# Two-layer network: gated state-space block, then gated differential attention with normalisation

A Trainium2 kernel in Tile, and a series of changes to it. Each change is traced through the code, then its result is given.

Layer 0 splits the scaled input into high and low parts `xh` and `xl`, projects it by `in_w` into u tiles (stored to `uds`) and z tiles (stored to `zds`), and runs a state-space block per 128 channels in the sequence given by `ORDER`. `glu` and `out0` then gate and project the result, with `R1` holding the reciprocal root mean square of each token. Layer 1 loops over 32 steps of head and query block: `scores` forms two softmaxes and combines them, `turn` transposes the result on TensorE, `mix` multiplies by the values and `head_norm` normalises and gates. The projections of the next head are spread over the steps by `PLAN`, and `final` applies the last normalisation and writes the output. Matrix products accumulate in PSUM from pools of few slots, and semaphores derived from the accesses of each tile order the engines and the DMAs.

## The inputs

The reference program's inputs, by name, type and shape:

~~~text
x: float32 [1, 1024, 1024]
a_norm_g: float32 [1, 1024]
a_in_w: float32 [1, 1024, 2048]
a_lambda_re: float32 [1, 64, 64]
a_lambda_im: float32 [1, 64, 64]
a_log_dt: float32 [1, 64]
a_b_re: float32 [1, 64, 64, 16]
a_b_im: float32 [1, 64, 64, 16]
a_c_re: float32 [1, 64, 16, 64]
a_c_im: float32 [1, 64, 16, 64]
a_d: float32 [1, 1024]
a_glu_w: float32 [1, 1024, 1024]
a_glu_b: float32 [1, 1024]
a_out_w: float32 [1, 1024, 1024]
kv_norm_g: float32 [1024]
kv_w: float32 [1024, 2048]
b_norm_g: float32 [1, 1024]
b_in_w: float32 [1, 1024, 2048]
b_lambda_q1: float32 [1, 64]
b_lambda_k1: float32 [1, 64]
b_lambda_q2: float32 [1, 64]
b_lambda_k2: float32 [1, 64]
b_subln_g: float32 [1, 128]
b_out_w: float32 [1, 1024, 1024]
final_norm_g: float32 [1024]
~~~

## The kernel

This version passes the check below. Parts that the changes do not touch are left out, as marked.

~~~python
import math
from contextlib import ExitStack
import concourse.bass as bass
import concourse.tile as tile
from concourse import mybir
from concourse.masks import make_identity
F32 = mybir.dt.float32
F32R = mybir.dt.float32r
BF16 = mybir.dt.bfloat16
I32 = mybir.dt.int32
AF = mybir.ActivationFunctionType
ALU = mybir.AluOpType
AX = mybir.AxisListType
PSUM = bass.MemoryType.PSUM
DRAM = bass.MemoryType.DRAM
P = 128
SEQ = 1024
D = 1024
KT = D // P
T = 8
NC_ = SEQ // T
NORM_EPS = 1e-6
SUBLN_EPS = 1e-5
LAM_INIT = 0.8 - 0.6 * math.exp(-0.3 * 1)
NH = 8
PLAN = ("", "k", "q", "gv")
DESCENDING = (1, 3, 5, 7)
YQ = 1
PIECES = ((512, 256), (0, 256), (256, 256), (768, 256))
EARLY, LATE = slice(0, 512), slice(512, SEQ)
NEG = -1e30
ORDER = ("t0 c0 u1 t1 u2 a0 c1 o0 t2 u3 a1 c2 o1 t3 u4 a2 c3 o2 t4 u5 a3 c4 o3 t5 u6 a4 c5 o4 t6 u7 a5 c6 o5 t7 a6 c7 o6 a7 "
         "o7").split()
SMALL = {}
_o = 0
# ... lines 36 to 39 left out
CUTS = (0, SMALL["d"][0], SMALL["glub"][0], SMALL["gkv"][0], _o)
def rd(ap):
    return ap.bitcast(F32)
class Trunk:
    def __init__(self, tc, I, out):
        self.tc, self.nc, self.I, self.out = tc, tc.nc, I, out
    def poly(self, out, x, coef):
        nc = self.nc
        nc.vector.tensor_scalar(out, x, coef[0], None, op0=ALU.mult)
        for c in coef[1:]:
            nc.vector.scalar_tensor_tensor(out, out, c, x, op0=ALU.add, op1=ALU.mult)
    def exp_acc(self, sp, out, x, n, tag):
        nc = self.nc
        MAGIC = 12582912.0
        t = [sp.tile([P, n], F32, name=f"{tag}{i}") for i in range(4)]
        xc, kf, r, p = t
        ki = sp.tile([P, n], I32, name=f"{tag}i")
# ... lines 57 to 71 left out
    def reduced(self, q, r, ang):
        V = self.nc.vector
        MAGIC = 12582912.0
# ... lines 75 to 85 left out
    def phasors(self, sp, out, ang, n):
        V = self.nc.vector
        MAGIC = 12582912.0
        W = 8 * n
        q1 = sp.tile([P, n], F32, name="scq")
        th, q, r, z, s, c, m = (sp.tile([P, W], F32, name=f"sc{i}") for i in range(7))
# ... lines 92 to 116 left out
        V.tensor_sub(co, co, t)
    def cmul(self, orr, oi, ar, ai, br, bi, t1, t2, eng=None):
        e = eng or self.nc.vector
        e.tensor_mul(t1, ar, br)
        e.tensor_mul(t2, ai, bi)
        e.tensor_sub(orr, t1, t2)
        e.tensor_mul(t1, ar, bi)
        e.tensor_mul(t2, ai, br)
        e.tensor_add(oi, t1, t2)
    def in_order(self, made):
        for a, b in zip(made, made[1:]):
            self.tc.add_manual_dep(b.ins, a.ins.name, mybir.DependencyInfo(
                mybir.DependencyClass.NoSync, mybir.DependencyReason.DATA), reason="in_order")
    def mm3(self, ps, wh, wl, xh, xl, first, last):
        mm = self.nc.tensor.matmul
        mm(ps, wh, xh, start=first, stop=False)
        mm(ps, wh, xl, start=False, stop=False)
        mm(ps, wl, xh, start=False, stop=last)
    def consts(self, cp):
        nc, I = self.nc, self.I
        self.small = cp.tile([P, CUTS[4] - CUTS[3]], F32, name="small")
        self.ident = cp.tile([P, P], F32, name="ident")
        self.small1 = cp.tile([P, 8], F32, name="small1")
        self.ones, self.mhalf = self.small1[:, 3:4], self.small1[:, 4:5]
        nc.vector.memset(self.ones, 1.0)
        self.onesr = cp.tile([P, 1], F32R, name="onesr")
        nc.scalar.copy(self.onesr, self.ones)
        self.tri = cp.tile([P, SEQ], BF16, name="tri")
        self.rcol = cp.tile([P, KT], F32, name="rcol")
        nc.vector.memset(self.mhalf, -0.5)
        nc.vector.memset(self.small1[:, 5:6], NORM_EPS)
        self.gq = cp.tile([P, KT], F32, name="gq")
    def load_consts(self):
        for n in ("ident", "tri"):
            self.nc.sync.dma_start(getattr(self, n), self.I[n])
        self.smalls = {}
        self.load_small(3, self.small)
    def load_small(self, i, t):
        self.smalls[i] = t
        self.nc.sync.dma_start(t, self.I["small"][:, CUTS[i]:CUTS[i + 1]])
    def sm(self, name):
        a, b = SMALL[name]
        i = next(i for i in range(4) if b <= CUTS[i + 1])
        return self.smalls[i][:, a - CUTS[i]:b - CUTS[i]]
    def ssm_setup(self, sp, tp):
        nc, I = self.nc, self.I
        V, S = nc.vector, nc.scalar
        n = 32
        tiles = lambda ap: ap.rearrange("p (t j) h -> p t (j h)", t=KT)
        C3 = self.C3 = sp.tile([P, KT, 3, 64], F32, name="C3")
        B3 = self.B3 = sp.tile([P, KT, 3, 64], F32, name="B3")
        bm = tp.tile([P, 2, n, 16], F32, name="bm")
# ... lines 169 to 173 left out
        self.delta = sp.tile([P, 16], F32, name="delta")
        nc.sync.dma_start(self.delta, I["delta"])
        tl = lambda nm: tp.tile([P, n], F32, name=nm)
        x, ex = (tp.tile([P, n + 2], F32, name=nm) for nm in ("ex0", "ex1"))
        S.copy(x[:, 0:n], self.sm("ldt"))
        lt, lv = tp.tile([P, 64], F32, name="lt"), self.sm("lam")
# ... lines 180 to 188 left out
        PH = tp.tile([P, 2, 8, n], F32, name="PH")
# ... lines 190 to 193 left out
        PW = tp.tile([P, 2, 9, n], F32, name="PW")
# ... lines 195 to 197 left out
        big = tp.tile([P, 2, 1024], F32, name="big")
# ... lines 199 to 203 left out
        D = self.D = sp.tile([P, 4, KT, 2, 32], F32, name="D")
# ... lines 205 to 232 left out
        m8 = self.m8 = sp.tile([P, n], F32, name="m8")
# ... lines 234 to 236 left out
        EE = big.rearrange("p r (s n w) -> p r s n w", s=2, w=16)
# ... lines 238 to 241 left out
        e1, e2 = (tp.tile([P, 2 * n, 4], F32, name=f"es{i}") for i in range(2))
# ... lines 243 to 251 left out
        ES3 = self.ES3 = sp.tile([P, KT, 3, 64], F32, name="ES3")
        ET4 = self.ET4 = sp.tile([P, KT, 4, 32], F32, name="ET4")
# ... lines 254 to 258 left out
    def product(self, tb, out, x0, x1, y0, y1, over):
        V = self.nc.vector
        t1, t2 = (tb.tile([P, 8, P], F32, name=f"w{i}").rearrange("p q (a b) -> p q a b", b=over) for i in range(2))
        for o, x, y in ((t1, x0, y0), (t2, x1, y1)):
            V.tensor_mul(o, x, y)
        V.tensor_add(out.rearrange("p q (a b) -> p q a b", b=over), t1, t2)
    def powers(self, b, tb, out, X, first, second, d):
        xv = lambda s: X[:, b, s:s + 2, :].rearrange("p r (j h) -> p (r j) h", h=16).unsqueeze(3).broadcast_to(
            [P, 8, 16, T])
        yv = lambda s: self.D[:, s, b].rearrange("p r (j k) -> p (r j) k", k=T).unsqueeze(2).broadcast_to(
            [P, 8, 16, T])
        self.product(tb, out.rearrange("p r j x -> p (r j) x"), xv(first), xv(second), yv(d), yv(d + 1), T)
    def ssm_in(self, b, sb, tb, ps):
        nc = self.nc
        t = {}
        bt = tb.tile([P, 2, 4, P], F32, name="bt")
        self.powers(b, tb, bt, self.B3, 1, 0, 2)
        bT = t["bT"] = sb.tile([P, 2, 4, P], F32, name="bT")
        for i in range(2):
            pt = ps.tile([P, 512], F32, name="ps")
# ... lines 279 to 281 left out
        E = t["E"] = sb.tile([P, 2, 4, NC_], F32, name="E")
# ... lines 283 to 288 left out
    def ssm_tables(self, b, t, sb, tb, ps, kd):
        nc = self.nc
        V, G, S = nc.vector, nc.gpsimd, nc.scalar
        M = t["M"] = tb.tile([P, 4, NC_], F32, name="M")
        G.memset(M[:, :, 0:1], 0.0)
        S.copy(M[:, :, 1:], self.m8[:, 4 * b:4 * b + 4].unsqueeze(2).broadcast_to([P, 4, NC_ - 1]))
        ca = t["ca"] = sb.tile([P, 2, 4, P], F32, name="ca")
        self.powers(b, tb, ca, self.C3, 0, 1, 0)
        bd = tb.tile([P, 3, 4, 32], F32, name="bd")
# ... lines 298 to 301 left out
        pk = ps.tile([P, 512], F32, name="ps")
# ... lines 303 to 313 left out
        kb = tb.tile([P, P], F32, name="kb")
# ... lines 315 to 321 left out
        kdt = kd.tile([8, P, P], F32, name="kd")
        nc.sync.dma_start(kdt.rearrange("g (h s) x -> (g h) s x", s=T), ks)
        toep = t["toep"] = sb.tile([P, 8, P], F32, name="toep")
        nc.sync.dma_start(toep, kdt.rearrange("g p x -> p g x"))
    def ssm_apply(self, b, t, sb, tb, ps, ud):
        nc = self.nc
        V, G = nc.vector, nc.gpsimd
        ug = sb.tile([P, 8, NC_], F32, name="ug")
        nc.sync.dma_start(ug, ud.rearrange("g p c -> p g c"))
        pb = ps.tile([P, 2, 512], F32, name="pb")
# ... lines 332 to 334 left out
        E = t["E"]
        v = sb.tile([P, 2, 4, NC_], F32, name="v")
        vs = tb.tile([P, 2, 4, NC_], F32, name="vs")
        w1, w2 = (tb.tile([P, 2, 4, NC_], F32, name=f"w{i}") for i in range(2))
# ... lines 339 to 347 left out
        X = v
# ... lines 349 to 356 left out
    def ssm_out(self, b, t, tb, ps, yd):
        nc = self.nc
        S = nc.scalar
        ug, X = t["ug"], t["X"]
        yb = tb.tile([P, 8, NC_], F32, name="yb")
        py = [ps.tile([P, 512], F32, name="ps") for q in range(2)]
# ... lines 363 to 378 left out
    def act(self, name):
        return self.ax.tile([P, SEQ], F32R, name=name, tag="act")
    def layer0(self, dbg=None):
        tc, nc, I = self.tc, self.nc, self.I
        V, G, S = nc.vector, nc.gpsimd, nc.scalar
        dr = self.dr
        ps = self.ps
        xh = [self.act(f"xh{k}") for k in range(KT)]
        xl = [self.act(f"xl{k}") for k in range(KT)]
        uds = [dr.tile([8, P, NC_], F32, name="ud") for _ in range(KT)]
        yds = [dr.tile([8, P, NC_], F32, name="yd") for _ in range(KT)]
        udv = [u.rearrange("g (h s) c -> (g h) (s c)", s=T) for u in uds]
        zds = [dr.tile([P, SEQ], F32, name="zd") for _ in range(KT)]
        pool = lambda es, n, b: es.enter_context(tc.tile_pool(name=n, bufs=b, reuse_waits="tile"))
        self.R1 = self.rp.enter_context(tc.tile_pool(name="r1", bufs=1, side="right", reuse_waits="tile")).tile(
            [P, SEQ], F32, name="R1")
        with ExitStack() as es:
            sp, ev = pool(es, "ssm", 1), pool(es, "ev", 2)
            stp = ExitStack()
            tp = pool(stp, "stp", 1)
            R = self.R1
            pcr = self.ps3.tile([P, 2, 512], F32, name="pb")
            sqs = []
            ga = tp.tile([P, KT], F32, name="ga")
            nc.sync.dma_start(ga, I["ga"])
            def prep_x(k, cuts):
                raw = tp.tile([P, SEQ], F32, name="xraw", bufs=3)
                g = ga[:, k:k + 1]
                for c in cuts:
                    nc.sync.dma_start(raw[:, c], I["xT"][k * P:(k + 1) * P, c])
                    S.activation(xh[k][:, c], raw[:, c], AF.Copy, scale=g)
                    V.scalar_tensor_tensor(xl[k][:, c], raw[:, c], g, rd(xh[k][:, c]), op0=ALU.mult,
                                           op1=ALU.subtract)
                sqs.append(tp.tile([P, SEQ], F32, name="rt0" if k else "ssum", bufs=2 if k else 1))
                S.activation(sqs[k], raw, AF.Square)
                if k:
                    V.tensor_add(sqs[0], sqs[0], sqs[k])
            def evac(m, pt):
                for h in range(2):
                    hs = slice(h * 512, h * 512 + 512)
                    o = ev.tile([P, 512], F32, name="evo")
                    if m < KT:
                        V.tensor_mul(o, pt[h], R[:, hs])
                        nc.sync.dma_start(udv[m][:, hs], o)
                    else:
                        S.copy(o, pt[h])
                        nc.scalar.dma_start(zds[m - KT][:, hs], o)
            pt0 = [[(ps if m < 2 else self.ps2).tile([P, 512], F32, name="ps") for h in range(2)] for m in range(3)]
            fst = ExitStack()
            fp = pool(fst, "first", 1)
            fw = []
            for k in range(KT):
                raw = fp.tile([P, 3 * P], F32, name="fw", bufs=3)
                hi = fp.tile([P, 3 * P], F32R, name=f"fh{k}")
                lo = fp.tile([P, 3 * P], F32R, name=f"fl{k}")
                nc.sync.dma_start(raw, I["in_w"][k * P:(k + 1) * P, D:D + 3 * P])
                S.copy(hi, raw)
                V.tensor_sub(lo, raw, rd(hi))
                prep_x(k, (slice(0, 512), slice(512, SEQ)) if k == 0 else (slice(0, SEQ),))
                if k == 0:
                    self.load_consts()
                    for i, pl in enumerate((tp, sp)):
                        self.load_small(i, pl.tile([P, CUTS[i + 1] - CUTS[i]], F32, name=f"small{i}"))
                fw.append((hi, lo))
            def first_z(k):
                for m in range(3):
                    ms = slice(m * P, (m + 1) * P)
                    self.mm_tile((fw[k][0][:, ms], fw[k][1][:, ms]), pt0[m], xh, xl, k)
            for k in range(KT):
                first_z(k)
            fst.close()
            for m in range(3):
                evac(KT + m, pt0[m])
            for q in range(KT):
                nc.tensor.matmul(pcr[:, 1, q:q + 1], sqs[0][:, q * P:(q + 1) * P], self.ones, start=True, stop=True)
            S.activation(self.rcol, pcr[:, 1, 0:KT], AF.Identity, bias=self.small1[:, 5:6], scale=1.0 / D)
            G.tensor_tensor(self.rcol, self.rcol, self.mhalf.broadcast_to([P, KT]), op=ALU.pow)
            self.norm_rows([pcr[:, q // 4, q % 4 * P:(q % 4 + 1) * P] for q in range(KT)], self.rcol)
            S.copy(R, pcr.rearrange("p h c -> p (h c)"))
            self.dense(I["in_w"], (0,), xh, xl, ps, evac)
            self.ssm_setup(sp, tp)
            V.memset(self.small1[:, 2:3], SUBLN_EPS)
            V.tensor_scalar(self.small1[:, 0:1], self.sm("subln"), 1.0 - LAM_INIT, None, op0=ALU.mult)
            V.tensor_scalar(self.gq, self.sm("gb"), 0.125, None, op0=ALU.mult)
            stp.close()
            yst = ExitStack()
            yq = yst.enter_context(tc.tile_pool(name="yq", bufs=YQ, side="right", reuse_waits="tile"))
            sb, tb = pool(es, "ssb", 2), pool(es, "sst", 1)
            self.ks = tb.tile([P, T, P], F32, name="ks")
            G.memset(self.ks, 0.0)
            psb = self.ps3
            t = {}
            ops = {
                "t": lambda b: t.update({b: self.ssm_in(b, sb, tb, self.ps2)}),
                "c": lambda b: self.ssm_tables(b, t[b], sb, tb, self.ps2, dr),
                "u": lambda b: self.dense(I["in_w"], (b,), xh, xl, ps, evac),
                "a": lambda b: self.ssm_apply(b, t[b], sb, tb, psb, uds[b]),
                "o": lambda b: self.ssm_out(b, t[b], tb, self.ps2, yds[b]),
            }
            for x in ORDER:
                ops[x[0]](int(x[1]))
            self.yraw = []
            for k in range(YQ):
                self.yraw.append(yq.tile([P, SEQ], F32, name="yq"))
                self.load_y(yds, k, self.yraw[k])
            self.dense(I["in_w"], range(11, 16), xh, xl, ps, evac)
        with ExitStack() as es:
            cd, cd1, yp = pool(es, "cd", 2), pool(es, "cd1", 1), pool(es, "y2p", 1)
            self.glu(yp, cd, ps, yds, zds)
            yst.close()
            self.out0(cd, cd1, ps)
        if dbg is not None and "y" in dbg:
            for b in range(KT):
                nc.sync.dma_start(dbg["y"][b], yds[b])
                nc.sync.dma_start(dbg["z"][b * P:(b + 1) * P], zds[b])
                nc.sync.dma_start(dbg["u"][b * P:(b + 1) * P], uds[b])
    def mm_tile(self, w, pt, xh, xl, k):
        for h in range(2):
            hs = slice(h * 512, h * 512 + 512)
            self.mm3(pt[h], w[0], w[1], xh[k][:, hs], xl[k][:, hs], k == 0, k == KT - 1)
    def dense(self, src, tiles, xh, xl, ps, done, gain=None, first=0):
        begun = []
        for m in tiles[:first]:
            wh, wl = self.load_m(src, 0, KT, m * P, P, gain)
            begun.append((m, wh, wl, [ps.tile([P, 512], F32, name="ps") for h in range(2)]))
        for ks in (range(KT - 1), (KT - 1,)):
            for m, wh, wl, pt in begun:
                for k in ks:
                    self.mm_tile((wh[:, k, :], wl[:, k, :]), pt, xh, xl, k)
        for m, wh, wl, pt in begun:
            done(m, pt)
        for m in tiles[first:]:
            wh, wl = self.load_m(src, 0, KT, m * P, P, gain)
            pt = [ps.tile([P, 512], F32, name="ps") for h in range(2)]
            for k in range(KT):
                self.mm_tile((wh[:, k, :], wl[:, k, :]), pt, xh, xl, k)
            done(m, pt)
    def load_y(self, yds, k, raw):
        self.nc.sync.dma_start(raw, yds[k].rearrange("g (h t) c -> (g h) (t c)", t=T))
    def glu(self, yp, cd, ps, yds, zds):
        nc, I = self.nc, self.I
        V, G, S = nc.vector, nc.gpsimd, nc.scalar
        yh, yl = [], []
        for k in range(KT):
            if k < YQ:
                raw = self.yraw[k]
            else:
                raw = cd.tile([P, SEQ], F32, name="yr", tag=("ya", "sg", "z")[k % 3])
                self.load_y(yds, k, raw)
            yh.append(self.act(f"yh{k}"))
            yl.append(self.act(f"yl{k}"))
            S.copy(yh[k], raw)
            V.tensor_sub(yl[k], raw, rd(yh[k]))
        self.y2h = [yp.tile([P, SEQ], F32R, name=f"y2h{k}") for k in range(KT)]
        self.y2l = [yp.tile([P, SEQ], F32R, name=f"y2l{k}") for k in range(KT)]
        self.load_small(2, yp.tile([P, KT], F32, name="glub"))
        def done(m, pt):
            z = cd.tile([P, SEQ], F32, name="z")
            nc.sync.dma_start(z, zds[m])
            sg = cd.tile([P, SEQ], F32, name="sg")
            a = cd.tile([P, SEQ], F32, name="ya")
            self.load_y(yds, m, a)
            G.tensor_mul(z, z, self.R1)
            G.tensor_mul(a, a, z)
            S.activation(z, z, AF.Sigmoid)
            for h in range(2):
                hs = slice(h * 512, h * 512 + 512)
                S.activation(sg[:, hs], pt[h], AF.Sigmoid, bias=self.sm("glub")[:, m:m + 1])
            V.tensor_mul(sg, sg, z)
            V.tensor_mul(sg, sg, a)
            S.copy(self.y2h[m], sg)
            V.tensor_sub(self.y2l[m], sg, rd(self.y2h[m]))
        self.dense(I["glu_w"], range(8), yh, yl, ps, done, first=2)
    def out0(self, cd, cd1, ps):
        nc, I = self.nc, self.I
        V, G, S = nc.vector, nc.gpsimd, nc.scalar
        ssum = cd1.tile([P, SEQ], F32, name="ssum2")
        self.h1h, self.h1l, self.h1d = [], [], []
        def done(m, pt):
            x = cd.tile([P, SEQ], F32, name="z")
            nc.sync.dma_start(x, I["xT"][m * P:(m + 1) * P, :])
            h1 = cd.tile([P, SEQ], F32, name="sg")
            hv = h1.rearrange("p (c s) -> p s c", s=T)
            for h in range(2):
                V.tensor_add(hv[:, 4 * h:4 * h + 4, :], pt[h].rearrange("p (s c) -> p s c", s=4),
                             x.rearrange("p (s c) -> p s c", s=T)[:, 4 * h:4 * h + 4, :])
            self.h1d.append(self.dr.tile([P, SEQ], F32, name="h1d"))
            nc.sync.dma_start(self.h1d[m], h1)
            self.h1h.append(self.act(f"h1h{m}"))
            self.h1l.append(self.act(f"h1l{m}"))
            S.copy(self.h1h[m], h1)
            V.tensor_sub(self.h1l[m], h1, rd(self.h1h[m]))
            if m == 0:
                S.activation(ssum, h1, AF.Square)
            else:
                sq = cd.tile([P, SEQ], F32, name="ya")
                S.activation(sq, h1, AF.Square)
                (V if m == KT - 1 else G).tensor_add(ssum, ssum, sq)
        self.tc.keep_in_program_order(S.preload_act_table_set("natural_log_exp_and_others"))
        self.dense(I["out_w"], range(8), self.y2h, self.y2l, ps, done)
        self.row_norm(self.ps2, ssum, self.R1, self.rcol)
    def row_norm(self, ps, ssum, R, rc):
        nc = self.nc
        n = R.shape[-1] // P
        pc = ps.tile([P, 512], F32, name="ps")
        for t in range(n):
            nc.tensor.matmul(pc[:, t:t + 1], ssum[:, t * P:(t + 1) * P], self.ones, start=True, stop=True)
        self.norm_col(pc[:, 0:n], rc[:, 0:n])
        for h in range(0, n, 4):
            w = min(4, n - h)
            pr = ps.tile([P, 512], F32, name="ps")
            self.norm_rows([pr[:, t * P:(t + 1) * P] for t in range(w)], rc[:, h:h + w])
            nc.scalar.copy(R[:, h * P:(h + w) * P], pr[:, 0:w * P])
    def norm_col(self, sums, rc):
        nc = self.nc
        nc.vector.tensor_scalar(rc, sums, 1.0 / D, NORM_EPS, op0=ALU.mult, op1=ALU.add)
        nc.gpsimd.tensor_tensor(rc, rc, self.mhalf.broadcast_to([P, rc.shape[-1]]), op=ALU.pow)
    def norm_rows(self, out, rc):
        for t, o in enumerate(out):
            self.nc.tensor.matmul(o, rc[:, t:t + 1].broadcast_to([P, P]), self.ident, start=True, stop=True)
    def gate(self, h, zg):
        nc = self.nc
        V, G, S = nc.vector, nc.gpsimd, nc.scalar
        for hs, pt in self.project(self.I["b_in_w"], D + h * P, self.sm("gb")):
            z = self.tq.tile([P, 512], F32, name="z", tag="xr", bufs=3)
            e = self.tq.tile([P, 512], F32, name="ze", bufs=1)
            V.tensor_mul(z, pt, self.R1[:, hs])
            V.tensor_scalar(e, z, -80.0, None, op0=ALU.max)
            S.activation(e, e, AF.Exp, scale=-1.0)
            S.activation(e, e, AF.Ln, bias=1.0)
            S.activation(e, e, AF.Exp, scale=-1.0)
            V.scalar_tensor_tensor(z, z, self.small1[:, 0:1], e, op0=ALU.mult, op1=ALU.mult)
            nc.sync.dma_start(zg[:, hs], z)
    def project(self, src, col, gain, xh=None, xl=None, nk=KT, halves=(0, 1), early=False, w=None):
        xh, xl = xh or self.h1h, xl or self.h1l
        if w is None:
            wh, wl = self.load_m(src, 0, nk, col, P, gain)
            w = [(wh[:, k, :], wl[:, k, :]) for k in range(nk)]
        for q in halves:
            hs = slice(q * 512, q * 512 + 512)
            pt = self.pst.tile([P, 512], F32, name="t") if early else self.psm.tile([P, 512], F32, name="pm")
            for k in range(nk):
                self.mm3(pt, *w[k], xh[k][:, hs], xl[k][:, hs], k == 0, k == nk - 1)
            yield hs, pt
    def load_early(self, src, col, gain):
        nc = self.nc
        raw = self.wp.tile([P, KT, P], F32, name="mraw", bufs=self.wraw)
        nc.sync.dma_start(raw, src[:, col:col + P].rearrange("(k p) n -> p k n", p=P))
        w = []
        for k in range(0, KT, 4):
            hi, lo = (self.pp.tile([P, 4, P], F32R, name=n) for n in ("ph", "pl"))
            self.split(hi, lo, raw[:, k:k + 4], gain[:, k:k + 4])
            w += [(hi[:, j, :], lo[:, j, :]) for j in range(4)]
        return w
    def split(self, hi, lo, raw, gain):
        for k in range(raw.shape[1]):
            g = gain[:, k:k + 1]
            self.nc.scalar.activation(hi[:, k, :], raw[:, k, :], AF.Copy, scale=g)
            self.nc.vector.scalar_tensor_tensor(lo[:, k, :], raw[:, k, :], g, rd(hi[:, k, :]), op0=ALU.mult,
                                                op1=ALU.subtract)
    def load_m(self, src, k0, nk, col, n, gain=None, slots=None):
        nc = self.nc
        pool, names = slots or (self.wp, ("mhi", "mlo"))
        hi, lo = (pool.tile([P, nk, n], F32R, name=x) for x in names)
        raw = self.wp.tile([P, nk, n], F32, name="mraw", bufs=self.wraw)
        nc.sync.dma_start(raw, src[k0 * P:(k0 + nk) * P, col:col + n].rearrange("(k p) n -> p k n", p=P))
        if gain is not None:
            self.split(hi, lo, raw, gain[:, k0:k0 + nk])
            return hi, lo
        nc.scalar.copy(hi, raw)
        nc.vector.tensor_sub(lo, raw, rd(hi))
        return hi, lo
    def project_kq(self, h, src, gain, kind, w=None):
        nc = self.nc
        V, G, S = nc.vector, nc.gpsimd, nc.scalar
        lo, hi = slice(0, 64), slice(64, 128)
        out = []
        if kind == "k":
            out = [self.st.tile([P, SEQ], F32R, name=f"k{i}") for i in range(2)]
        for i, (hs, pt) in enumerate(self.project(src, h * P, gain, early=h == 0 and kind == "q", w=w)):
            xr = self.tq.tile([P, 512], F32, name="xr", bufs=3)
            xe = self.tq.tile([P, 512], F32, name="ze", bufs=1)
            xs = self.xs[i]
            S.copy(xe, pt)
            V.tensor_mul(xr, pt, self.RC[:, hs])
            for o in (0, 64):
                for a, b in ((o, o + 32), (o + 32, o)):
                    nc.sync.dma_start(xs[a:a + 8], xe[b:b + 8])
            G.tensor_mul(xs, xs, self.RS[:, hs])
            V.tensor_add(xr, xr, xs)
            if kind == "k":
                A, B = (t[:, hs] for t in out)
                S.copy(A[lo], xr[lo])
                S.copy(B[hi], xr[hi])
                V.tensor_sub(A[hi], xr[lo], rd(A[lo]))
                V.tensor_sub(B[lo], xr[hi], rd(B[hi]))
                continue
            A, B = (self.qp.tile([P, 512], F32R, name=f"q{i}") for i in range(2))
            Z, Y = self.padded[i]
# ... lines 678 to 685 left out
    def load_v(self, hp):
        return [self.load_m(self.I["kv_w"], 4 * i, 4, 1024 + hp * 256, 256, self.sm("gkv")) for i in range(2)]
    def project_v(self, hp, w=None):
        nc = self.nc
        V, G, S = nc.vector, nc.gpsimd, nc.scalar
        w = w or self.load_v(hp)
        vh = [self.vp.tile([P, KT, P], F32R, name="vh") for _ in range(2)]
        vl = [self.vp.tile([P, KT, P], F32R, name="vl") for _ in range(2)]
        for t2 in range(4):
            pt = self.pst.tile([P, 512], F32, name="t") if hp == 0 and t2 >= 2 else self.psm.tile([P, 512], F32, name="pm")
# ... lines 696 to 712 left out
    def scores(self, ks, qs, qb):
        nc = self.nc
        V, G, S = nc.vector, nc.gpsimd, nc.scalar
        mm = nc.tensor.matmul
        out = []
        for i in (2 * qb, 2 * qb + 1):
            L = (i + 1) * P
            nb = 1 if L <= 512 else 2
            w = L // nb
            q2 = qs[i // 4]
            qt = slice(i % 4 * P, (i % 4 + 1) * P)
            e = []
            tiny = self.tiny.tile([P, 8], F32, name="tiny")
            nmx, sm, rr, rho = (tiny[:, a:b] for a, b in ((0, 2), (2, 4), (4, 6), (6, 7)))
            sps = [self.pss.tile([P, 2, 512], F32, name="s") for m in range(2)]
            for c in range(nb):
                cs = slice(c * w, (c + 1) * w)
                for m in range(2):
                    mm(sps[m][:, c, :w], q2[m][:, qt], ks[m][:, cs], start=True, stop=False)
                    mm(sps[m][:, c, :w], q2[2 + m][:, qt], ks[m][:, cs], start=False, stop=True)
            for m in range(2):
                sp = sps[m]
                em = self.ep.tile([P, SEQ - P * (1 - i % 2) * (1 - m)], F32, name=f"e{m}{i % 2 if m == 0 else 0}", bufs=2 - m)
                blocks = lambda t: t.rearrange("p (b x) -> p b x", b=nb)
                V.tensor_tensor_reduce(out=blocks(em[:, :L]), in0=sp[:, 0:nb, :w], in1=blocks(self.tri[:, SEQ - L:]),
                                       scale=-1.0, scalar=3e38, op0=ALU.add, op1=ALU.min, accum_out=nmx[:, m:m + 1])
                S.activation(em[:, :L], em[:, :L], AF.Exp, bias=nmx[:, m:m + 1], scale=-1.0,
                             accum_out=sm[:, m:m + 1])
                e.append(em)
                V.reciprocal(rr[:, m:m + 1], sm[:, m:m + 1])
                if m == 0:
                    S.activation(em[:, :L], em[:, :L], AF.Copy, scale=rr[:, 0:1])
            V.tensor_mul(rho, rr[:, 1:2], self.small1[:, 1:2])
            p = e[0]
            V.scalar_tensor_tensor(p[:, :L], e[1][:, :L], rho, p[:, :L], op0=ALU.mult, op1=ALU.add)
            out.append(p)
        return out
    def turn(self, p, qb):
        nc = self.nc
        V, S = nc.vector, nc.scalar
        out = []
        for j2 in range(qb + 1):
            tp = self.pst.tile([P, 2, 2, P], F32, name="t")
            ph = self.pp.tile([P, 2, 2, P], F32R, name="ph")
            pl = self.pp.tile([P, 2, 2, P], F32R, name="pl")
            full = j2 < qb
            for jj in range(2):
                for ii in range(2):
                    if full or jj == 0 or ii == 1:
                        j = 2 * j2 + jj
                        nc.tensor.transpose(tp[:, jj, ii, :], p[ii][:, j * P:(j + 1) * P], self.ident)
            for jj, ii in ([(slice(0, 2), slice(0, 2))] if full else [(0, slice(0, 2)), (1, slice(1, 2))]):
                S.copy(ph[:, jj, ii, :], tp[:, jj, ii, :])
                V.tensor_sub(pl[:, jj, ii, :], tp[:, jj, ii, :], rd(ph[:, jj, ii, :]))
            out.append((ph, pl))
        return out
    def mix(self, pt, v, qb):
        mm = self.nc.tensor.matmul
        o = self.pst.tile([P, 512], F32, name="t")
# ... lines 772 to 779 left out
        ob = self.op.tile([P, 256], F32, name="ob")
        sq = self.op.tile([P, 256], F32, name="sq", bufs=1)
        sh, sl = (self.op.tile([P, 256], F32R, name=f"sq{x}", bufs=1) for x in "hl")
# ... lines 783 to 787 left out
    def head_norm(self, ob, sq, sh, sl, zg, dst, qb):
        nc = self.nc
        V, S = nc.vector, nc.scalar
        ss = self.pst.tile([P, 512], F32, name="t")
        nc.tensor.matmul(ss[:, 0:256], self.onesr.broadcast_to([P, P]), sh, start=True, stop=False)
        nc.tensor.matmul(ss[:, 0:256], self.onesr.broadcast_to([P, P]), sl, start=False, stop=True)
        S.activation(sq, ss[:, 0:256], AF.Ln, bias=self.small1[:, 2:3], scale=1.0 / P)
        S.activation(sq, sq, AF.Exp, scale=-0.5)
        qs = slice(qb * 256, qb * 256 + 256)
        zt = self.op.tile([P, 256], F32, name="zt", bufs=1)
        nc.sync.dma_start(zt, zg[:, qs])
        nc.gpsimd.tensor_mul(ob, ob, zt)
        nc.gpsimd.tensor_mul(ob, ob, sq)
        if len(dst) == 1:
            nc.sync.dma_start(dst[0][:, qs], ob)
        else:
            S.copy(dst[0][:, qs], ob)
            V.tensor_sub(dst[1][:, qs], ob, rd(dst[0][:, qs]))
    def layer1(self, dbg=None):
        tc, nc, I = self.tc, self.nc, self.I
        V, G, S = nc.vector, nc.gpsimd, nc.scalar
        zg = [self.dr.tile([P, SEQ], F32, name="zg") for _ in range(NH)]
        og = [self.dr.tile([P, SEQ], F32, name="og") for _ in range(NH)]
        self.close_mm()
        with ExitStack() as es:
            pool = lambda n, b, **k: es.enter_context(tc.tile_pool(name=n, bufs=b, reuse_waits="tile", **k))
            rp = self.rp.enter_context(tc.tile_pool(name="rope", bufs=1, reuse_waits="tile"))
            self.RC = rp.tile([P, SEQ], F32, name="RC")
            self.RS = rp.tile([P, SEQ], F32, name="RS")
            self.xs = [rp.tile([P, 512], F32, name=f"xs{i}") for i in range(2)]
# ... lines 818 to 825 left out
            self.vp = self.rp.enter_context(tc.tile_pool(name="vp", bufs=3, reuse_waits="tile"))
            self.tq, self.st, self.qp = pool("tq", 2), pool("st", 2), pool("qp", 2)
            zp = pool("zp", 1)
            self.padded = [[zp.tile([P, 512], F32R, name=f"z{i}{j}") for j in range(2)] for i in range(2)]
            for z in self.padded:
                for x in z:
                    G.memset(x.bitcast(F32), 0.0)
            self.ep, self.pp, self.op, self.tiny = pool("ep", 2), pool("pp", 4), pool("op", 2), pool("tiny", 4)
            self.pst, self.pss = pool("pst", 2, space=PSUM), pool("pss", 2, space=PSUM)
            self.psm = self.rp.enter_context(tc.tile_pool(name="psm", bufs=2, space=PSUM, side="right",
                                                          reuse_waits="tile"))
            vs, kq = {}, {}
            units = {
                "k": lambda h: kq.setdefault(h, []).append(self.project_kq(h, I["kv_w"], self.sm("gkv"), "k")),
                "q": lambda h: kq[h].append(self.project_kq(h, I["b_in_w"], self.gq, "q")),
                "v": lambda h: vs.update(zip((h, h + 1), self.project_v(h // 2))) if h % 2 == 0 else None,
                "g": lambda h: self.gate(h, zg[h]),
            }
            wv = self.load_v(0)
            wk = self.load_early(I["kv_w"], 0, self.sm("gkv"))
            vs.update(zip((0, 1), self.project_v(0, wv)))
            kq[0] = [self.project_kq(0, I["kv_w"], None, "k", wk)]
            units["q"](0)
            steps = [(h, 3 - qb if h in DESCENDING else qb) for h in range(NH) for qb in range(4)]
            nxt = self.scores(*kq[0], steps[0][1])
            self.gate(0, zg[0])
            norm = None
            for n, (h, qb) in enumerate(steps):
                cur = nxt
# ... lines 855 to 857 left out
                if h + 1 < NH:
                    for u in PLAN[n % 4]:
                        units[u](h + 1)
                pt = self.turn(cur, qb)
                if norm:
                    self.head_norm(*norm)
                if (h, n % 4) == (NH - 1, 0):
                    oh, ol = ([self.act(f"{x}{k}") for k in range(KT)] for x in ("oh", "ol"))
                    for k in range(NH - 1):
                        self.gated(og[k], EARLY, oh[k], ol[k])
                dst = (og[h],) if h < NH - 1 else (oh[h], ol[h])
                norm = (*self.mix(pt, vs[h], qb), zg[h], dst, qb)
            self.head_norm(*norm)
            parts = self.out1(og, oh, ol)
        self.final(oh, ol, *parts)
        self.rp.close()
    def gated(self, og, hs, oh, ol):
        nc = self.nc
        raw = self.tq.tile([P, 512], F32, name="fr", tag="xr", bufs=3)
        nc.sync.dma_start(raw, og[:, hs])
        nc.scalar.copy(oh[:, hs], raw)
        nc.vector.tensor_sub(ol[:, hs], raw, rd(oh[:, hs]))
    def out1(self, og, oh, ol):
# ... lines 881 to 889 left out
        held = [self.psm.tile([P, 512], F32, name="pm") for _ in w]
# ... lines 891 to 895 left out
    def final(self, oh, ol, early, w, held):
        tc, nc, I = self.tc, self.nc, self.I
        V, G, S = nc.vector, nc.gpsimd, nc.scalar
        with ExitStack() as es:
            pool = lambda n, b, **k: es.enter_context(tc.tile_pool(name=n, bufs=b, reuse_waits="tile", **k))
# ... lines 901 to 908 left out
            for c0, n in PIECES:
                cs = slice(c0, c0 + n)
                ssum = op.tile([P, 512], F32, name="ssum3")[:, 0:n]
                h2, pairs = [], []
                part, last = c0 < 512, c0 == PIECES[-1][0]
                for m in range(KT):
# ... lines 915 to 917 left out
                    else:
                        pt = ps.tile([P, 512], F32, name="pf")[:, 0:n]
# ... lines 920 to 925 left out
                    else:
                        if m % 2 == 0:
                            pair = hp.tile([P, 2, n], F32, name="h2")
                            pairs.append(pair)
                        t = pair[:, m % 2, :]
                        h1 = fe.tile([P, n], F32, name=f"fh{n}")
# ... lines 932 to 935 left out
                    else:
                        sq = fe.tile([P, 512], F32, name="fsq")[:, 0:n]
# ... lines 938 to 943 left out
                R2 = op.tile([P, 512], F32, name="R2")[:, 0:n]
                if last:
                    pr = ps2.tile([P, 512], F32, name="ps")[:, 0:n]
# ... lines 947 to 956 left out
    def scale_out(self, h2, pairs, R, cs):
        nc = self.nc
        for m in range(KT):
            if m % 2:
                nc.gpsimd.tensor_mul(h2[m], h2[m], R)
            else:
                nc.vector.scalar_tensor_tensor(h2[m], h2[m], self.sm("gf")[:, m:m + 1], R, op0=ALU.mult, op1=ALU.mult)
            if not pairs:
                nc.sync.dma_start(self.out[m * P:(m + 1) * P, cs], h2[m])
            elif m % 2:
                nc.sync.dma_start(self.out[(m - 1) * P:(m + 1) * P, cs].rearrange("(a p) n -> p a n", p=P),
                                  pairs[m // 2])
    def open_mm(self):
        es = self.mm_stack = ExitStack()
        pool = lambda n, b, **k: es.enter_context(self.tc.tile_pool(name=n, bufs=b, reuse_waits="tile", **k))
        self.ps, self.ps2 = pool("ps", 4, space=PSUM), pool("ps2", 2, space=PSUM)
        self.ps3 = pool("ps3", 1, space=PSUM)
    def close_mm(self):
        self.mm_stack.close()
    def run(self, dbg=None):
        tc, nc = self.tc, self.nc
        with tc.tile_pool(name="const", bufs=1) as cp, tc.tile_pool(name="dr", bufs=8, space=DRAM) as dr, \
             tc.tile_pool(name="actx", bufs=16) as ax:
            self.dr, self.ax, self.rp = dr, ax, ExitStack()
            self.wp, self.wraw = self.rp.enter_context(tc.tile_pool(name="wp", bufs=2, reuse_waits="tile")), 1
# ... lines 982 to 1030 left out
def kernel(**inputs):
# ... lines 1032 to 1036 left out
    ins = {n: nc.dram_tensor("in_" + n, a.shape, mybir.dt.from_np(a.dtype), kind="ExternalInput").ap()
           for n, a in arrays.items()}
    out = nc.dram_tensor("outT", (D, SEQ), F32, kind="ExternalOutput").ap()
# ... lines 1040 to 1044 left out
~~~

## The check

Each version is built for the chip and then run in the instruction-level simulator with its race detector on. The run must end, and the outputs must be finite and agree with the reference within bounds. A version can fail by a data race (a PSUM bank conflict among them), a semaphore race, a deadlock, NaN or inf, wrong values, a read of memory that it has not written, or a refusal by the build. The simulator fills memory that was never written with NaN and refuses most reads of bytes that still belong to an earlier tile. Tile gives a tile its slot at its first write; tiles of one tag take their slots in the order in which the code first writes them, while other ready work may be reordered; a deadlock over slots is found when the kernel is built.

## Change 1, to the kernel above

~~~diff
--- before.py
+++ after.py
@@ -422,7 +422,7 @@
                         nc.sync.dma_start(udv[m][:, hs], o)
                     else:
                         S.copy(o, pt[h])
-                        nc.scalar.dma_start(zds[m - KT][:, hs], o)
+                        nc.sync.dma_start(zds[m - KT][:, hs], o)
             pt0 = [[(ps if m < 2 else self.ps2).tile([P, 512], F32, name="ps") for h in range(2)] for m in range(3)]
             fst = ExitStack()
             fp = pool(fst, "first", 1)
@@ -431,7 +431,7 @@
                 raw = fp.tile([P, 3 * P], F32, name="fw", bufs=3)
                 hi = fp.tile([P, 3 * P], F32R, name=f"fh{k}")
                 lo = fp.tile([P, 3 * P], F32R, name=f"fl{k}")
-                nc.sync.dma_start(raw, I["in_w"][k * P:(k + 1) * P, D:D + 3 * P])
+                nc.sync.dma_start(raw, I["in_w"][k * P:(k + 1) * P, 0:3 * P])
                 S.copy(hi, raw)
                 V.tensor_sub(lo, raw, rd(hi))
                 prep_x(k, (slice(0, 512), slice(512, SEQ)) if k == 0 else (slice(0, SEQ),))
~~~

This change issues the `zds` stores of `evac` from the sync queue instead of the scalar queue, and loads the first three weight tiles from columns `0:3 * P` of `in_w` instead of `D:D + 3 * P`. Two things are to be checked: whether each `evo` tile stays intact until its store to `zds` has read it, and whether the columns held in `fw` are those of the tiles that `evac(KT + m, pt0[m])` stores.

`o = ev.tile([P, 512], F32, name="evo")` comes from pool `ev`, which has two slots. For a z tile `S.copy(o, pt[h])` writes it and the store reads it. The third `evo` gets a slot only after an earlier one is released, and the release waits for every accessor of that tile, the store included. That wait follows from the accesses and not from the issuing queue, so each `evo` is intact when the sync queue's store reads it.

`raw` now holds columns 0 to 383 of `in_w`. `first_z` multiplies `ms` of `hi` and `lo` into `pt0[m]`, so `pt0[0]` to `pt0[2]` hold the products of u tiles 0 to 2. `evac(KT + m, pt0[m])` takes the branch `m >= KT` and copies them to `zds[0]` to `zds[2]`.

The z weights start at column `D`. The later `dense` over `range(11, 16)` fills only `zds[3]` to `zds[7]`, so columns 1024 to 1407 are never used. `glu` loads `zds[m]`, scales it by `self.R1` and gates with it: three of eight tiles are gated by finite but wrong data.

Verdict: it gives wrong values.

Result: the version gave wrong values.

~~~text
output 0 (1, 1024, 1024): relative error 1.313e+00 (under 2e-2 is asked for); farthest at (0, 303, 843): 102.14676666259766 for -66.19408416748047
~~~

## Change 2, to the kernel above

~~~diff
--- before.py
+++ after.py
@@ -29,7 +29,7 @@
 PIECES = ((512, 256), (0, 256), (256, 256), (768, 256))
 EARLY, LATE = slice(0, 512), slice(512, SEQ)
 NEG = -1e30
-ORDER = ("t0 c0 u1 t1 u2 a0 c1 o0 t2 u3 a1 c2 o1 t3 u4 a2 c3 o2 t4 u5 a3 c4 o3 t5 u6 a4 c5 o4 t6 u7 a5 c6 o5 t7 a6 c7 o6 a7 "
+ORDER = ("t0 c0 t1 u3 a0 c1 o0 t2 u4 a1 c2 o1 t3 u5 a2 c3 o2 t4 u6 a3 c4 o3 t5 u7 a4 c5 o4 t6 a5 c6 o5 t7 a6 c7 o6 a7 "
          "o7").split()
 SMALL = {}
 _o = 0
@@ -399,6 +399,10 @@
             R = self.R1
             pcr = self.ps3.tile([P, 2, 512], F32, name="pb")
             sqs = []
+            pick = tp.tile([P, 2], F32, name="pick")
+            G.memset(pick, 0.0)
+            for r in range(4):
+                G.memset(pick[32 * r:32 * r + 1, r // 2:r // 2 + 1], 1.0)
             ga = tp.tile([P, KT], F32, name="ga")
             nc.sync.dma_start(ga, I["ga"])
             def prep_x(k, cuts):
@@ -409,10 +413,8 @@
                     S.activation(xh[k][:, c], raw[:, c], AF.Copy, scale=g)
                     V.scalar_tensor_tensor(xl[k][:, c], raw[:, c], g, rd(xh[k][:, c]), op0=ALU.mult,
                                            op1=ALU.subtract)
-                sqs.append(tp.tile([P, SEQ], F32, name="rt0" if k else "ssum", bufs=2 if k else 1))
+                sqs.append(tp.tile([P, SEQ], F32, name="rt0", bufs=3))
                 S.activation(sqs[k], raw, AF.Square)
-                if k:
-                    V.tensor_add(sqs[0], sqs[0], sqs[k])
             def evac(m, pt):
                 for h in range(2):
                     hs = slice(h * 512, h * 512 + 512)
@@ -422,7 +424,7 @@
                         nc.sync.dma_start(udv[m][:, hs], o)
                     else:
                         S.copy(o, pt[h])
-                        nc.scalar.dma_start(zds[m - KT][:, hs], o)
+                        nc.sync.dma_start(zds[m - KT][:, hs], o)
             pt0 = [[(ps if m < 2 else self.ps2).tile([P, 512], F32, name="ps") for h in range(2)] for m in range(3)]
             fst = ExitStack()
             fp = pool(fst, "first", 1)
@@ -431,7 +433,7 @@
                 raw = fp.tile([P, 3 * P], F32, name="fw", bufs=3)
                 hi = fp.tile([P, 3 * P], F32R, name=f"fh{k}")
                 lo = fp.tile([P, 3 * P], F32R, name=f"fl{k}")
-                nc.sync.dma_start(raw, I["in_w"][k * P:(k + 1) * P, D:D + 3 * P])
+                nc.sync.dma_start(raw, I["in_w"][k * P:(k + 1) * P, 0:3 * P])
                 S.copy(hi, raw)
                 V.tensor_sub(lo, raw, rd(hi))
                 prep_x(k, (slice(0, 512), slice(512, SEQ)) if k == 0 else (slice(0, SEQ),))
@@ -440,22 +442,33 @@
                     for i, pl in enumerate((tp, sp)):
                         self.load_small(i, pl.tile([P, CUTS[i + 1] - CUTS[i]], F32, name=f"small{i}"))
                 fw.append((hi, lo))
-            def first_z(k):
+            def first_u(k):
                 for m in range(3):
                     ms = slice(m * P, (m + 1) * P)
                     self.mm_tile((fw[k][0][:, ms], fw[k][1][:, ms]), pt0[m], xh, xl, k)
+            late = KT - 2
             for k in range(KT):
-                first_z(k)
-            fst.close()
-            for m in range(3):
-                evac(KT + m, pt0[m])
+                if k < late:
+                    first_u(k)
+                for h in range(2):
+                    r = 64 * h + k % 2 * 32
+                    nc.tensor.matmul(pcr[r:r + 32, 0, :], self.ones.broadcast_to([P, 32]),
+                                     sqs[k][:, h * 512:h * 512 + 512], start=k < 2, stop=k >= KT - 2,
+                                     tile_position=(0, r))
+            part = tp.tile([P, SEQ], F32, name="rt0", bufs=3)[:, 0:512]
+            S.copy(part, pcr[:, 0, :])
             for q in range(KT):
-                nc.tensor.matmul(pcr[:, 1, q:q + 1], sqs[0][:, q * P:(q + 1) * P], self.ones, start=True, stop=True)
+                nc.tensor.matmul(pcr[:, 1, q:q + 1], part[:, q % 4 * P:(q % 4 + 1) * P], pick[:, q // 4:q // 4 + 1],
+                                 start=True, stop=True)
             S.activation(self.rcol, pcr[:, 1, 0:KT], AF.Identity, bias=self.small1[:, 5:6], scale=1.0 / D)
             G.tensor_tensor(self.rcol, self.rcol, self.mhalf.broadcast_to([P, KT]), op=ALU.pow)
             self.norm_rows([pcr[:, q // 4, q % 4 * P:(q % 4 + 1) * P] for q in range(KT)], self.rcol)
             S.copy(R, pcr.rearrange("p h c -> p (h c)"))
-            self.dense(I["in_w"], (0,), xh, xl, ps, evac)
+            for k in range(late, KT):
+                first_u(k)
+            fst.close()
+            for m in range(3):
+                evac(m, pt0[m])
             self.ssm_setup(sp, tp)
             V.memset(self.small1[:, 2:3], SUBLN_EPS)
             V.tensor_scalar(self.small1[:, 0:1], self.sm("subln"), 1.0 - LAM_INIT, None, op0=ALU.mult)
@@ -481,9 +494,9 @@
             for k in range(YQ):
                 self.yraw.append(yq.tile([P, SEQ], F32, name="yq"))
                 self.load_y(yds, k, self.yraw[k])
-            self.dense(I["in_w"], range(11, 16), xh, xl, ps, evac)
+            self.dense(I["in_w"], range(8, 16), xh, xl, ps, evac)
         with ExitStack() as es:
-            cd, cd1, yp = pool(es, "cd", 2), pool(es, "cd1", 1), pool(es, "y2p", 1)
+            yp, cd, cd1 = pool(es, "y2p", 1), pool(es, "cd", 2), pool(es, "cd1", 1)
             self.glu(yp, cd, ps, yds, zds)
             yst.close()
             self.out0(cd, cd1, ps)
@@ -496,18 +509,8 @@
         for h in range(2):
             hs = slice(h * 512, h * 512 + 512)
             self.mm3(pt[h], w[0], w[1], xh[k][:, hs], xl[k][:, hs], k == 0, k == KT - 1)
-    def dense(self, src, tiles, xh, xl, ps, done, gain=None, first=0):
-        begun = []
-        for m in tiles[:first]:
-            wh, wl = self.load_m(src, 0, KT, m * P, P, gain)
-            begun.append((m, wh, wl, [ps.tile([P, 512], F32, name="ps") for h in range(2)]))
-        for ks in (range(KT - 1), (KT - 1,)):
-            for m, wh, wl, pt in begun:
-                for k in ks:
-                    self.mm_tile((wh[:, k, :], wl[:, k, :]), pt, xh, xl, k)
-        for m, wh, wl, pt in begun:
-            done(m, pt)
-        for m in tiles[first:]:
+    def dense(self, src, tiles, xh, xl, ps, done, gain=None):
+        for m in tiles:
             wh, wl = self.load_m(src, 0, KT, m * P, P, gain)
             pt = [ps.tile([P, 512], F32, name="ps") for h in range(2)]
             for k in range(KT):
@@ -548,7 +551,7 @@
             V.tensor_mul(sg, sg, a)
             S.copy(self.y2h[m], sg)
             V.tensor_sub(self.y2l[m], sg, rd(self.y2h[m]))
-        self.dense(I["glu_w"], range(8), yh, yl, ps, done, first=2)
+        self.dense(I["glu_w"], range(8), yh, yl, ps, done)
     def out0(self, cd, cd1, ps):
         nc, I = self.nc, self.I
         V, G, S = nc.vector, nc.gpsimd, nc.scalar
~~~

This change computes u tiles 0–2 first, moves z tiles 8–10 to the later `dense`, sums squares on TensorE in four row groups of `pcr`, and drops `first` from `dense`. Two things are to be checked: whether each `start=k < 2` matmul leaves the other row groups' sums in `pcr` intact, and whether every `uds` and `zds` tile is written, with `R` ready for u, before its reader.

`pcr[r:r + 32, 0, :]` is 512 fp32 columns, one bank, on the 32 partitions from `r = 64 * h + k % 2 * 32`. Tiles `k = 0` and `k = 1` start rows 0, 64 and 32, 96, and each later `k` adds to the two quadrants of its parity. The Trainium skill's page "PSUM — Partial Sum Buffer" states that a starting matmul clears written-bits only in the quadrants it writes, so the four sums stay independent. `pick` has ones at partitions 0 and 32 in column 0 and at 64 and 96 in column 1, so the product with `part` adds even and odd `k`.

From `sqs[3]` on, the `rt0` slot that `sqs[k]` needs is freed by the two `pcr` matmuls of `sqs[k - 3]`, which need nothing from `sqs[k]`.

`evac(m, pt0[m])` writes `uds[0]` to `uds[2]` after `S.copy(R, ...)` and before any `a`. In `ORDER`, `u3` to `u7` each precede the `a` of the same index. `range(8, 16)` fills all eight `zds` before `glu`. `dense` without `first` still takes each tile once.

Verdict: it passes the check.

Result: the version passed the check.

## Change 3, to the kernel above

~~~diff
--- before.py
+++ after.py
@@ -29,7 +29,7 @@
 PIECES = ((512, 256), (0, 256), (256, 256), (768, 256))
 EARLY, LATE = slice(0, 512), slice(512, SEQ)
 NEG = -1e30
-ORDER = ("t0 c0 u1 t1 u2 a0 c1 o0 t2 u3 a1 c2 o1 t3 u4 a2 c3 o2 t4 u5 a3 c4 o3 t5 u6 a4 c5 o4 t6 u7 a5 c6 o5 t7 a6 c7 o6 a7 "
+ORDER = ("t0 c0 t1 u3 a0 c1 o0 t2 u4 a1 c2 o1 t3 u5 a2 c3 o2 t4 u6 a3 c4 o3 t5 u7 a4 c5 o4 t6 a5 c6 o5 t7 a6 c7 o6 a7 "
          "o7").split()
 SMALL = {}
 _o = 0
@@ -399,6 +399,10 @@
             R = self.R1
             pcr = self.ps3.tile([P, 2, 512], F32, name="pb")
             sqs = []
+            pick = tp.tile([P, 2], F32, name="pick")
+            G.memset(pick, 0.0)
+            for r in range(4):
+                G.memset(pick[32 * r:32 * r + 1, r // 2:r // 2 + 1], 1.0)
             ga = tp.tile([P, KT], F32, name="ga")
             nc.sync.dma_start(ga, I["ga"])
             def prep_x(k, cuts):
~~~

This change replaces `ORDER` with a sequence that has no `u1` or `u2` and runs `u3` to `u7` earlier, and it adds a small tile `pick` filled by GpSimd memsets. Two things are to be checked: whether the memsets of `pick` at partitions `32 * r` are legal and fit pool `tp`, and whether every `uds[b]` is written before `ssm_apply` reads it.

`pick` is `[P, 2]` in fp32, 8 bytes per partition, under a tag of its own in `tp`, so it takes no other tile's slot. The first memset fills it with zeros. The four others write one partition each, at 0, 32, 64 and 96, in columns 0, 0, 1 and 1. All are GpSimd writes to SBUF, each of the four later ones ordered after the first as overlapping writes of one tile, and no printed line reads `pick`. This place is harmless.

`uds[b]` is written only by `evac` with `m < KT`, through `udv[m]`. `self.dense(I["in_w"], (0,), xh, xl, ps, evac)` writes `uds[0]`. `evac(KT + m, pt0[m])` goes to `zds`, and the last `dense` covers `range(11, 16)`, also `zds`. The new `ORDER` supplies `u3`, `u4`, `u5`, `u6` and `u7`. That is six of eight tiles: `uds[1]` and `uds[2]` have no writer.

After `a0`, the entry `a1` calls `ssm_apply` with `uds[1]`, whose DMA into `ug` reads the whole `[8, P, NC_]` tile of DRAM never written. That memory holds NaN throughout.

Verdict: it produces NaN or inf.

Result: the version produced NaN or inf.

~~~text
NonfiniteError: ud_103 has 131072 nan elements, 100%
~~~

## Change 4, on top of change 2

This one passes the check and is taken as given; a later change starts from it.

~~~diff
--- before.py
+++ after.py
@@ -604,7 +604,7 @@
         V, G, S = nc.vector, nc.gpsimd, nc.scalar
         for hs, pt in self.project(self.I["b_in_w"], D + h * P, self.sm("gb")):
             z = self.tq.tile([P, 512], F32, name="z", tag="xr", bufs=3)
-            e = self.tq.tile([P, 512], F32, name="ze", bufs=1)
+            e = self.tq.tile([P, 512], F32, name="ze", bufs=2)
             V.tensor_mul(z, pt, self.R1[:, hs])
             V.tensor_scalar(e, z, -80.0, None, op0=ALU.max)
             S.activation(e, e, AF.Exp, scale=-1.0)
@@ -627,18 +627,14 @@
         nc = self.nc
         raw = self.wp.tile([P, KT, P], F32, name="mraw", bufs=self.wraw)
         nc.sync.dma_start(raw, src[:, col:col + P].rearrange("(k p) n -> p k n", p=P))
+        nc.gpsimd.tensor_mul(raw, raw, gain.unsqueeze(2).broadcast_to([P, KT, P]))
         w = []
         for k in range(0, KT, 4):
             hi, lo = (self.pp.tile([P, 4, P], F32R, name=n) for n in ("ph", "pl"))
-            self.split(hi, lo, raw[:, k:k + 4], gain[:, k:k + 4])
+            nc.scalar.copy(hi, raw[:, k:k + 4])
+            nc.vector.tensor_sub(lo, raw[:, k:k + 4], rd(hi))
             w += [(hi[:, j, :], lo[:, j, :]) for j in range(4)]
         return w
-    def split(self, hi, lo, raw, gain):
-        for k in range(raw.shape[1]):
-            g = gain[:, k:k + 1]
-            self.nc.scalar.activation(hi[:, k, :], raw[:, k, :], AF.Copy, scale=g)
-            self.nc.vector.scalar_tensor_tensor(lo[:, k, :], raw[:, k, :], g, rd(hi[:, k, :]), op0=ALU.mult,
-                                                op1=ALU.subtract)
     def load_m(self, src, k0, nk, col, n, gain=None, slots=None):
         nc = self.nc
         pool, names = slots or (self.wp, ("mhi", "mlo"))
@@ -646,8 +642,7 @@
         raw = self.wp.tile([P, nk, n], F32, name="mraw", bufs=self.wraw)
         nc.sync.dma_start(raw, src[k0 * P:(k0 + nk) * P, col:col + n].rearrange("(k p) n -> p k n", p=P))
         if gain is not None:
-            self.split(hi, lo, raw, gain[:, k0:k0 + nk])
-            return hi, lo
+            nc.gpsimd.tensor_mul(raw, raw, gain[:, k0:k0 + nk].unsqueeze(2).broadcast_to([P, nk, n]))
         nc.scalar.copy(hi, raw)
         nc.vector.tensor_sub(lo, raw, rd(hi))
         return hi, lo
@@ -660,7 +655,7 @@
             out = [self.st.tile([P, SEQ], F32R, name=f"k{i}") for i in range(2)]
         for i, (hs, pt) in enumerate(self.project(src, h * P, gain, early=h == 0 and kind == "q", w=w)):
             xr = self.tq.tile([P, 512], F32, name="xr", bufs=3)
-            xe = self.tq.tile([P, 512], F32, name="ze", bufs=1)
+            xe = self.tq.tile([P, 512], F32, name="ze", bufs=2)
             xs = self.xs[i]
             S.copy(xe, pt)
             V.tensor_mul(xr, pt, self.RC[:, hs])
@@ -742,12 +737,11 @@
                 S.activation(em[:, :L], em[:, :L], AF.Exp, bias=nmx[:, m:m + 1], scale=-1.0,
                              accum_out=sm[:, m:m + 1])
                 e.append(em)
-                V.reciprocal(rr[:, m:m + 1], sm[:, m:m + 1])
-                if m == 0:
-                    S.activation(em[:, :L], em[:, :L], AF.Copy, scale=rr[:, 0:1])
-            V.tensor_mul(rho, rr[:, 1:2], self.small1[:, 1:2])
+            V.reciprocal(rr, sm)
+            V.scalar_tensor_tensor(rho, sm[:, 0:1], self.small1[:, 1:2], rr[:, 1:2], op0=ALU.mult, op1=ALU.mult)
             p = e[0]
             V.scalar_tensor_tensor(p[:, :L], e[1][:, :L], rho, p[:, :L], op0=ALU.mult, op1=ALU.add)
+            G.tensor_scalar(p[:, :L], p[:, :L], rr[:, 0:1], 1.0, op0=ALU.mult, op1=ALU.mult)
             out.append(p)
         return out
     def turn(self, p, qb):
@@ -833,7 +827,7 @@
             for z in self.padded:
                 for x in z:
                     G.memset(x.bitcast(F32), 0.0)
-            self.ep, self.pp, self.op, self.tiny = pool("ep", 2), pool("pp", 4), pool("op", 2), pool("tiny", 4)
+            self.ep, self.pp, self.op, self.tiny = pool("ep", 2), pool("pp", 3), pool("op", 2), pool("tiny", 4)
             self.pst, self.pss = pool("pst", 2, space=PSUM), pool("pss", 2, space=PSUM)
             self.psm = self.rp.enter_context(tc.tile_pool(name="psm", bufs=2, space=PSUM, side="right",
                                                           reuse_waits="tile"))
~~~

## Change 5, to the kernel above

~~~diff
--- before.py
+++ after.py
@@ -409,10 +409,8 @@
                     S.activation(xh[k][:, c], raw[:, c], AF.Copy, scale=g)
                     V.scalar_tensor_tensor(xl[k][:, c], raw[:, c], g, rd(xh[k][:, c]), op0=ALU.mult,
                                            op1=ALU.subtract)
-                sqs.append(tp.tile([P, SEQ], F32, name="rt0" if k else "ssum", bufs=2 if k else 1))
+                sqs.append(tp.tile([P, SEQ], F32, name="rt0", bufs=3))
                 S.activation(sqs[k], raw, AF.Square)
-                if k:
-                    V.tensor_add(sqs[0], sqs[0], sqs[k])
             def evac(m, pt):
                 for h in range(2):
                     hs = slice(h * 512, h * 512 + 512)
@@ -422,7 +420,7 @@
                         nc.sync.dma_start(udv[m][:, hs], o)
                     else:
                         S.copy(o, pt[h])
-                        nc.scalar.dma_start(zds[m - KT][:, hs], o)
+                        nc.sync.dma_start(zds[m - KT][:, hs], o)
             pt0 = [[(ps if m < 2 else self.ps2).tile([P, 512], F32, name="ps") for h in range(2)] for m in range(3)]
             fst = ExitStack()
             fp = pool(fst, "first", 1)
~~~

This change puts all the squares tiles `sqs` under tag `rt0` with three slots, removes the `tensor_add` into `sqs[0]`, and issues the `zds` stores from the sync queue. Two things are to be checked: whether the `pcr` matmuls that read `sqs[0]` see the sum of squares over all `KT` tiles, and whether three `rt0` slots serve eight tiles while `sqs[0]` is still to be read.

`sqs.append(tp.tile([P, SEQ], F32, name="rt0", bufs=3))` makes eight tiles, and `S.activation(sqs[k], raw, AF.Square)` writes only the squares of channel block `k` into the tile. The removed `V.tensor_add(sqs[0], sqs[0], sqs[k])` was the one line that joined them. The matmuls into `pcr[:, 1, q:q + 1]` still take `sqs[0][:, q * P:(q + 1) * P]` against `self.ones`, so each token receives the sum over 128 channels.

`scale=1.0 / D` still divides by 1024. `self.rcol` is the power -0.5 of about one eighth of the mean square, and `R`, copied from `pcr`, is too large and varies with the first block alone. `evac` multiplies every u tile by it, and `glu` multiplies every z by `self.R1`.

As to the slots, `sqs[0]` holds one of three until those matmuls have read it. `sqs[1]` to `sqs[7]` have no reader, so each is released after its write, and the other two slots serve all seven. The sync queue's stores of `evo` keep their tracked order. The kernel ends with finite data built on a wrong norm.

Verdict: it gives wrong values.

Result: the version gave wrong values.

~~~text
output 0 (1, 1024, 1024): relative error 8.148e-01 (under 2e-2 is asked for); farthest at (0, 829, 465): 50.63319778442383 for -56.878875732421875
~~~

## Change 6, on top of change 4

~~~diff
--- before.py
+++ after.py
@@ -494,9 +494,9 @@
             for k in range(YQ):
                 self.yraw.append(yq.tile([P, SEQ], F32, name="yq"))
                 self.load_y(yds, k, self.yraw[k])
-            self.dense(I["in_w"], range(8, 16), xh, xl, ps, evac)
+            self.dense(I["in_w"], range(11, 16), xh, xl, ps, evac)
         with ExitStack() as es:
-            yp, cd, cd1 = pool(es, "y2p", 1), pool(es, "cd", 2), pool(es, "cd1", 1)
+            cd, cd1, yp = pool(es, "cd", 2), pool(es, "cd1", 1), pool(es, "y2p", 1)
             self.glu(yp, cd, ps, yds, zds)
             yst.close()
             self.out0(cd, cd1, ps)
@@ -509,8 +509,18 @@
         for h in range(2):
             hs = slice(h * 512, h * 512 + 512)
             self.mm3(pt[h], w[0], w[1], xh[k][:, hs], xl[k][:, hs], k == 0, k == KT - 1)
-    def dense(self, src, tiles, xh, xl, ps, done, gain=None):
-        for m in tiles:
+    def dense(self, src, tiles, xh, xl, ps, done, gain=None, first=0):
+        begun = []
+        for m in tiles[:first]:
+            wh, wl = self.load_m(src, 0, KT, m * P, P, gain)
+            begun.append((m, wh, wl, [ps.tile([P, 512], F32, name="ps") for h in range(2)]))
+        for ks in (range(KT - 1), (KT - 1,)):
+            for m, wh, wl, pt in begun:
+                for k in ks:
+                    self.mm_tile((wh[:, k, :], wl[:, k, :]), pt, xh, xl, k)
+        for m, wh, wl, pt in begun:
+            done(m, pt)
+        for m in tiles[first:]:
             wh, wl = self.load_m(src, 0, KT, m * P, P, gain)
             pt = [ps.tile([P, 512], F32, name="ps") for h in range(2)]
             for k in range(KT):
~~~

This change narrows the last layer-0 `dense` over `in_w` from `range(8, 16)` to `range(11, 16)`, opens `cd` and `cd1` before `yp`, and restores the `first` parameter of `dense` with default 0. Two things are to be checked: whether every `zds[m]` that `glu` loads has been written, and whether `dense` with `first=0` still computes each tile of `tiles` exactly once.

`zds[m - KT]` is written only in `evac` for `m >= KT`. In the version it starts from, the first three accumulators take columns `0:3 * P` of `in_w`, and `evac(m, pt0[m])` with `m` from 0 to 2 sends them to `uds`. The entries `u3` to `u7` also have indices below `KT`. So the last `dense` of layer 0 is the only source of z, and with `range(11, 16)` it writes `zds[3]` to `zds[7]`. `zds[0]`, `zds[1]` and `zds[2]` have no writer.

In `glu`, `done(0, pt)` issues `nc.sync.dma_start(z, zds[0])`, a read of a whole DRAM tile never written, which holds NaN. `G.tensor_mul(z, z, self.R1)` would carry it into the gate.

With `first=0`, `tiles[:0]` is empty, so `begun` stays empty and the loops over it do nothing. `tiles[first:]` is the whole range or tuple, and each tile is loaded, multiplied over `KT` slabs and passed to `done` once. Opening `cd` and `cd1` ahead of `yp` changes no contents. The missing tiles 8 to 10 alone leave the gate without data.

Verdict: it produces NaN or inf.

Result: the version produced NaN or inf.

~~~text
NonfiniteError: zd_118 has 131072 nan elements, 100%
~~~
